# A change to a kernel

A Trainium2 kernel in raw Bass. Each change is traced through the code before it is run; then its result is given, and at the end why.

## The inputs

From the reference program:

~~~python
D_MODEL = 1024
BATCH = 1
SEQ = 2048
DEPTH = 2
DEC_BATCH = 1
DEC_SEQ = 64
PAST_LEN = 1024
CHUNK = 64
N_MIXERS = 2
E_A = D_MODEL
CONV_W = 31
CONV_STATE = CONV_W - 1
E_B = 2 * D_MODEL
H_B = 8
DH_B = E_B // H_B
SGU_CHUNK = 128
EPS = 1e-6
N_A = (DEPTH + 1) // 2
N_B = DEPTH // 2
kernel_name = "chunk_causal_conformer_gmlp_hybrid_step"
_drawn_inputs = setup_inputs
def setup_inputs(seed: int = 0) -> dict:
    key = jax.random.key(seed)
    ks = jax.random.split(key, 20)
    f32 = jnp.float32
    n = jax.random.normal
    return {
        "x_prompt": n(ks[0], (BATCH, SEQ, D_MODEL), f32),
        "x_sample": n(ks[1], (DEC_BATCH, DEC_SEQ, D_MODEL), f32),
        "state_conv": n(ks[2], (N_A, DEC_BATCH, CONV_STATE, E_A), f32) * 0.5,
        "pre_norm_g": 1.0 + 0.02 * n(ks[3], (DEPTH, D_MODEL), f32),
        "post_norm_g": 1.0 + 0.02 * n(ks[4], (DEPTH, D_MODEL), f32),
        "a_w_in": n(ks[5], (N_A, D_MODEL, 3 * E_A), f32) * D_MODEL ** -0.5,
        "a_conv_w": n(ks[6], (N_A, CONV_W, E_A), f32) * CONV_W ** -0.5,
        "a_conv_b": 0.02 * n(ks[7], (N_A, E_A), f32),
        "a_ln_g": 1.0 + 0.02 * n(ks[8], (N_A, E_A), f32),
        "a_ln_b": 0.02 * n(ks[9], (N_A, E_A), f32),
        "a_w_out": n(ks[10], (N_A, E_A, D_MODEL), f32) * E_A ** -0.5,
        "b_w_in": n(ks[11], (N_B, D_MODEL, 3 * E_B), f32) * D_MODEL ** -0.5,
        "b_ln_g": 1.0 + 0.02 * n(ks[12], (N_B, E_B), f32),
        "b_ln_b": 0.02 * n(ks[13], (N_B, E_B), f32),
        "b_w_s": n(ks[14], (N_B, H_B, SGU_CHUNK, SGU_CHUNK), f32) * SGU_CHUNK ** -0.5,
        "b_s_bias": 1.0 + 0.02 * n(ks[15], (N_B, H_B, SGU_CHUNK), f32),
        "b_w_out": n(ks[16], (N_B, E_B, D_MODEL), f32) * E_B ** -0.5,
    }
def setup_inputs(seed=0):
    import zlib
    import numpy as np
    out = dict(_drawn_inputs(seed))
    spreads = {}
    factors = {'post_norm_g': 2.692,
     'a_ln_g': 2.868,
     'a_ln_b': 3.126,
     'b_ln_g': 2.904,
     'b_ln_b': 2.776,
     'b_s_bias': 6.014}
    for name, (base, spread) in spreads.items():
        noise = np.random.default_rng([zlib.crc32(name.encode()), seed]).standard_normal(out[name].shape)
        drawn = base * np.exp(spread * noise) if base else spread * noise
        out[name] = __import__('jax').numpy.asarray(drawn.astype(out[name].dtype))
    for name, factor in factors.items():
        out[name] = (out[name] * factor).astype(out[name].dtype)
    return out
~~~

## The kernel

This version passes the check below. Parts that the changes do not touch are left out, as marked.

~~~python
from contextlib import ExitStack
import concourse.bass as bass
from concourse import mybir
P = 128
D = 1024
EA = 1024
EB = 2048
N_PROMPT, N_SAMPLE = 2048, 64
NT = N_PROMPT + N_SAMPLE
TAPS = 31
EVEN, ODD = 16, 15
HIST = TAPS - 1
GROUPS = 8
KD = D // P
KB = EB // P
JA = EA // P
NTILES = 17
PADDED = HIST + N_PROMPT + HIST + N_SAMPLE
EPS = 1e-6
ORG = (0, 1024)
WIDTH = (1024, 1088)
TILES = (range(0, 8), range(8, 17))
CHUNKS = (((0, 512), (512, 512)), ((0, 364), (364, 364), (728, 360)))
NCH = (2, 3)
UNITS_A = 3 * JA
CONV_W = (1024, 1024 + HIST + N_SAMPLE)
NBLK = 2 * JA
AT_EVEN, AT_ODD = 1, 1 + EVEN
AT_Y0 = AT_ODD + ODD
AT_OVER, AT_BOTH = AT_Y0 + 1, AT_Y0 + 2
STEPS = AT_BOTH + EVEN
VW = 512
NQ = EB // VW
TH = tuple(w // 2 for w in WIDTH)
NG = (1, 2)
GW = tuple(t // n for t, n in zip(TH, NG))
SUBS = tuple(KB * n for n in NG)
KH = KD // 2
LEFT = {"M1": "A11", "M2": "A12", "M3": "S4", "M4": "A22", "M5": "S1", "M6": "S2", "M7": "S3"}
RIGHT = {"M1": "B11", "M2": "B21", "M3": "B22", "M4": "T4", "M5": "T1", "M6": "T2", "M7": "T3"}
SLOTS = ("T3", "B11", "T2", "T1", "B21")
# ... lines 42 to 57 stand in the diff
        steps[key] = (k, hi)
        for b in range(NBLK):
            if k <= STEPS * b + AT_Y0 - 1 < hi:
                read.setdefault(key, []).append(b)
            if k <= STEPS * b + STEPS - 1 < hi:
                ends.setdefault(key, []).append(b)
        k = hi
    assert k == NBLK * STEPS
    return steps, read, ends
def build(nc, x, wa_in, wa_out, wb_v, wb_uz, wb_out, hist, conv_w, chan_par, pre_g, post_g, b_gb, ws_t, s_bias,
          consts, y_out, conv_out, v_out):
    fp32 = mybir.dt.float32
    f32r = mybir.dt.float32r
    ALU = mybir.AluOpType
    ACT = mybir.ActivationFunctionType
    c_d = nc.dram_tensor("c_scratch", [JA, P, PADDED], fp32).ap()
    y_d = nc.dram_tensor("y_scratch", [NTILES, P, KD, P], fp32).ap()
    zs_d = nc.dram_tensor("silu_z_scratch", [NTILES, P, KD, P], fp32).ap()
    x1_d = nc.dram_tensor("x1_scratch", [NT, D], fp32).ap()
    v_d = nc.dram_tensor("v_scratch", [NT, EB], fp32).ap()
    s_d = nc.dram_tensor("s_scratch", [NTILES, P, KB, P], fp32).ap()
    ctx = ExitStack()
    with ctx:
        base = (nc.sbuf_base + 31) // 32 * 32
        top = nc.sbuf_usable_end // 32 * 32
# ... lines 83 to 217 left out
        for h, (b22, t4, b22_raw, t4_raw) in enumerate(((r1_at + 49152, r1_at + 53248, r1_at + 59392, m_at + 17920),
                                                        (r1_at + 46080, r1_at + 58880, r1_at + 30464, c_at + 17408))):
            QBh.append({n: at(o, f"{n}h{h}", [P, KH * P], f32r) for n, o in (("B22", b22), ("T4", t4))})
            QBl.append({n: at(o + 2048, f"{n}l{h}", [P, KH * P], f32r) for n, o in (("B22", b22), ("T4", t4))})
            B22r.append([at(w_at + 22528, f"B22r{h}0", [P, KH * P]), at(b22_raw, f"B22r{h}1", [P, KH * P])])
            T4r.append(at(t4_raw, f"T4r{h}", [P, KH * P]))
        def q_raw_of(h, b, j):
            if b in SLOTS:
                return QWr[:, SLOTS.index(b), 1, :]
            return {"B12": B12r, "B22": B22r[h][j % 2], "T4": T4r[h]}[b][:, :]
        QAh, QAl = [], []
        for h, sums in enumerate(((("S1", r1_at, r1_at + 8192), ("S2", r1_at + 32768, r1_at + 40960),
# ... lines 230 to 233 left out
            for i in range(2):
                for k in range(2):
                    part = (slice(None), slice(k * KH, (k + 1) * KH), slice(i * TH[h], (i + 1) * TH[h]))
                    hi[f"A{i + 1}{k + 1}"], lo[f"A{i + 1}{k + 1}"] = HBh[h][part], HBl[h][part]
# ... lines 238 to 240 left out
            hi["S4"], lo["S4"] = hi["A21"], lo["A21"]
# ... lines 242 to 244 left out
        SR = [{"S1": [(all_k, at(r1_at + 8192, "S1r0", [P, KH, TH[0]])[:, :, :])],
               "S2": [(all_k, at(r1_at + 40960, "S2r0", [P, KH, TH[0]])[:, :, :])],
               "S3": [(all_k, at(e_at, "S3r0", [P, KH, TH[0]])[:, :, :])],
               "S4": [(all_k, at(r2_at + KD * WIDTH[0] * 4, "S4r0", [P, KD, WIDTH[0]])[:, 0:KH, TH[0]:])]},
              {"S1": [(all_k, at(r1_at, "S1r1", [P, KH, TH[1]])[:, :, :])],
# ... lines 250 to 252 left out
               "S4": [(all_k, at(c_at + 8704, "S4r1", [P, KH, TH[1]])[:, :, :])]}]
# ... lines 254 to 317 left out
        def unit_a(n):
            return n // UNITS_A, n % UNITS_A // 3, n % 3
        a_pos, a_free, count = {}, [], {"sig": 0, "prod": 0, "zs": 0}
        a_order = [(n, c) for c in range(2) for n in range(3)]
        a_order += [(n, c) for n in range(3, 2 * UNITS_A) for c in range(NCH[n // UNITS_A])]
# ... lines 323 to 327 left out
        def a_end(n):
            return a_pos[n, NCH[n // UNITS_A] - 1] + 1
# ... lines 330 to 360 left out
        def q_split(h, b, j):
            i = SPLITS.index(b) if b in SPLITS else 0 if SLOTS.index(b) < 2 else 1
            return len(SPLITS) * (KB * h + j) + i + 1
        def q_summed(h, b, j):
            return len(SUMS) * (KB * h + j) + SUMS.index(b) + 1
        def q_arrived(h, b, j):
            return (u_raw + [q_raw])[("B11", "B21", "B12", "B22").index(b)], 16 * (KB * h + j + 1)
# ... lines 368 to 383 left out
        ADDED = [[("S1a", 0), ("S1b", 0), ("S1c", 0), ("S2a", 0), ("S2b", 0)]
                 + [(f"S3{c}", i) for c in "abc" for i in range(len(SR[h]["S3"]))]
                 + [(f"S4{c}", 0) for c in "abc"] for h in range(2)]
        SPLIT = [[("S2", 0), ("S1", 0), ("S3", 0), ("S4", 0)],
                 [("S2", 0), ("S3", 0), ("S3", 1), ("S1", 0), ("S4", 0)]]
# ... lines 389 to 430 left out
        def _(sp):
# ... lines 432 to 435 left out
            def a_load(n):
                if n >= 3:
                    sp.wait_ge(a_mm, a_end(n - 3))
                sp.dma_start(kp(raw[n % 3]), wa_in[n % UNITS_A, :, :]).then_inc(a_raw[n % 3], 16)
# ... lines 440 to 449 left out
            def c_loads(key):
                for b in conv_read.get(key, []):
                    if b + 1 < NBLK:
                        c_load(b + 1)
            def wo_load(h, k):
                if k == 0 and h == 0:
                    sp.wait_ge(a_mm, a_end(UNITS_A - 1))
# ... lines 457 to 469 left out
            def o_load_z(t):
# ... lines 471 to 473 left out
                if t == 1:
                    sp.wait_ge(a_mm, a_end(2 * UNITS_A - 1))
# ... lines 476 to 486 left out
            def o_loads(h):
# ... lines 488 to 490 left out
                if h == 0:
                    sp.wait_ge(a_mm, a_end(2 * UNITS_A - 1))
# ... lines 493 to 515 left out
            def q_load(h, b, j):
                if j > 0:
                    if b == "B12":
                        sp.wait_ge(q_sum, q_summed(h, "T3", j - 1))
# ... lines 520 to 523 left out
                if b == "B22" and j > 1:
                    sp.wait_ge(u_lo, q_split(h, "B22", j - 2))
                if b == "B22" and j == 1:
# ... lines 527 to 532 left out
            def v_stage(h):
# ... lines 534 to 539 left out
                for b in ("B12", "B22", "B11", "B21"):
# ... lines 541 to 544 left out
                for q in range(NQ):
                    if 2 <= q + 1 < NQ:
                        v_load(h, q + 1)
                    for i in range(n):
                        if h == 0 and i < 8:
                            c_loads(("V", q, i))
# ... lines 551 to 566 left out
            def wb_load(h, i):
                k, last = K_ORDER[h][i], SUBS[h] - 1
                if h == 0 and k == 0:
                    sp.wait_ge(u_mm, q_mm(h, "M5", last))
                if h == 0 and k == 4:
                    sp.wait_ge(u_mm, q_mm(h, "M4", last))
                    sp.wait_ge(q_add, q_added(h, "C21", last))
                if h == 1 and k == 5:
                    sp.wait_ge(u_mm, q_mm(h, "M7", last))
                if h == 1 and k == 0:
                    sp.wait_ge(u_mm, q_mm(h, "M5", last))
                if h == 1 and k == 3:
                    sp.wait_ge(u_mm, q_mm(h, "M3", last))
                if h == 1 and k == 6:
                    sp.wait_ge(u_mm, q_mm(h, "M4", last))
                    sp.wait_ge(u_mu, q_gated(h, 1, KB - 1))
                sp.dma_start(rawb[k // 8][:, k % 8, :], wb_out[k * P:(k + 1) * P, :]).then_inc(w_raw[k], 16)
            def s_load(t, part=1):
                h, i = half_of(t), t - TILES[half_of(t)][0]
                ks, done = slice(0, KB), b_lds[t % 2]
                if i == 0 and part == 0:
                    ks = slice(0, EARLY)
                    sp.wait_ge(u_sst, 16 * KB * h + 16 * (h + 1) * EARLY)
                    sp.wait_ge(u_mm, q_mm(h, "M7", SUBS[h] - 1))
                if i == 0 and part == 1:
                    ks, done = slice(EARLY, KB), b_ldp
                    sp.wait_ge(u_sst, u_stored(h))
                if i == 1:
                    sp.wait_ge(u_mev, KB * (h + 1))
                    if h == 1:
                        sp.wait_ge(u_vst, 16 * KB)
                if i >= 2:
                    sp.wait_ge(o_main, bi(t) - 1)
                sp.dma_start(st7[t % 2][:, ks, 0:rows(t)], s_d[t, :, ks, 0:rows(t)]).then_inc(done, 16)
            def b_load_x(t):
                if t >= 2:
                    sp.wait_ge(b_st[t % 2], 16 * (t // 2))
                sp.dma_start(x7[t % 2][0:rows(t), :], rows_of(x1_d, t)).then_inc(n1_ld[t % 2], 16)
            def q_stage(h):
                vt_load(h, 0)
                if h == 0:
                    sp.wait_ge(q_slo, s_split(h, "S3"))
                    sbb_load(h)
                for j in range(KB):
                    if j + 1 < KB:
                        for b in ("B12", "B22", "B11", "B21"):
                            q_load(h, b, j + 1)
                        vt_load(h, j + 1)
                    if h == 0:
                        for part in range(3):
                            c_loads(("U", j, part))
# ... lines 618 to 639 stand in the diff
                        o_load_y(10)
                if h == 0:
                    for k in range(KD):
                        wo_load(1, k)
            x_load(0)
            sp.dma_start(con[:, :], consts).then_inc(ld_con, 16)
            sp.dma_start(gpre[:, :], pre_g[0:1, :].to_broadcast([P, D])).then_inc(n1_g, 16)
            for t in range(1, 4):
                x_load(t)
            a_load(0)
            x_load(4)
            a_load(1)
            x_load(5)
            a_load(2)
            for t in range(6, 8):
                x_load(t)
            sp.dma_start(par[:, :], chan_par).then_inc(ld_par, 16)
            sp.dma_start(c_d[:, :, HIST + N_PROMPT:2 * HIST + N_PROMPT], hist).then_inc(ld_hist, 16)
            for t in range(8, 11):
                x_load(t)
            sp.wait_ge(n1_sc, 6)
            sp.dma_start(cw[:, :, :], conv_w).then_inc(ld_cw, 16)
            for n in range(2 * UNITS_A):
                if n + 3 < 2 * UNITS_A:
# ... lines 664 to 669 left out
                c_loads(("A", n))
# ... lines 671 to 686 left out
        def _(pool):
# ... lines 688 to 695 left out
            def c_store(b):
                h, j = b // JA, b % JA
                pool.wait_ge(a_prod, a_count(UNITS_A * h + 3 * j + 1, NCH[h] - 1))
# ... lines 699 to 702 left out
            def z_store(b):
                h, j = b // JA, b % JA
                pool.wait_ge(a_zs, a_count(UNITS_A * h + 3 * j + 2, NCH[h] - 1))
# ... lines 706 to 709 left out
            def y_stores(key):
                for b in conv_ends.get(key, []):
                    h, j = b // JA, b % JA
                    pool.wait_ge(a_conv, b + 1)
                    full, tail = tiled(y_d, h, j)
                    nc.gpsimd.dma_start(full, yc[:, 0:1024].rearrange("p (t n) -> p t n", n=P)).then_inc(a_yst, 16)
                    if h == 1:
                        nc.gpsimd.dma_start(tail, yc[:, 1024 + HIST:CONV_W[1]]).then_inc(a_yst, 16)
# ... lines 718 to 733 left out
            def v_stage(h):
                first, n = TILES[h][0], len(TILES[h])
                for q in range(NQ):
                    for i in range(n):
                        u, t = v_index(h, q, i), first + i
                        pool.wait_ge(v_gel, u + 1)
                        nc.gpsimd.dma_start(v_d[t * P:t * P + rows(t), q * VW:(q + 1) * VW], vb[u % 5][0:rows(t), :])\
                            .then_inc(v_st[u % 5], 16)
                        if h == 0:
                            y_stores(("V", q, i))
                pool.wait_ge(v_agg, first + n)
                s = slice(first, first + n)
                nc.gpsimd.tensor_scalar(vmv[:, s, 1], vmv[:, s, 1], EPS, None, ALU.add).then_inc(v_eps, 1)
                pool.wait_ge(v_eps, h + 1)
                nc.gpsimd.tensor_tensor(vrs[:, s], vmv[:, s, 1], half_neg[:, 0:n], ALU.pow).then_inc(v_rs, 1)
            def s_store(h, j):
                pool.wait_ge(u_mz, KB * h + j + 1)
                full, tail = tiled(s_d, h, j)
                nc.gpsimd.dma_start(full, m6[:, 0:1024].rearrange("p (t n) -> p t n", n=P)).then_inc(u_sst, 16)
                if h == 1:
                    nc.gpsimd.dma_start(tail, m6[:, 1024:1088]).then_inc(u_sst, 16)
            def u_stage(h):
                for j in range(KB):
                    if j >= 1:
                        s_store(h, j - 1)
                    if h == 1:
                        pool.wait_ge(u_vo, j + 1)
                        nc.gpsimd.dma_start(v_out[:, j * P:(j + 1) * P], vo[:, :]).then_inc(u_vst, 16)
                    if h == 0:
                        for part in range(3):
# ... lines 764 to 769 stand in the diff
                    pool.wait_ge(o_post, bi(t) + 1)
                    nc.gpsimd.dma_start(rows_of(y_out, t), x7[t % 2][0:rows(t), :]).then_inc(b_st[t % 2], 16)
                    if h == 0:
                        y_stores(("B", i))
                        if i in (5, 6):
                            ln_rsqrt(i + 3)
            nc.gpsimd.memset(half_neg[:, :], -0.5).then_inc(c_neg, 1)
            pool.wait_ge(c_neg, 1)
            for t in range(9):
                n1_rsqrt(t)
            for n in range(2 * UNITS_A):
                h, j, m = unit_a(n)
                for i in (2 * n, 2 * n + 1):
                    if 9 + i < NTILES:
                        n1_rsqrt(9 + i)
                if m == 1:
                    c_store(JA * h + j)
                if m == 2:
                    z_store(JA * h + j)
                y_stores(("A", n))
                if n in (44, 45):
                    ln_rsqrt(n - 44)
            pool.wait_ge(a_cst, c_stored(NBLK - 1))
            nc.gpsimd.dma_start(conv_out[:, :, 0, :], c_d[:, :, N_PROMPT:N_PROMPT + HIST].rearrange("j p n -> p j n"))\
# ... lines 794 to 811 left out
        def _(act):
# ... lines 813 to 828 left out
            def a_chunk(n, c):
# ... lines 830 to 842 left out
                if c == (1 if n < 3 else 0):
                    if 3 <= n + 2 < 2 * UNITS_A:
# ... lines 845 to 903 left out
            def v_stage(h):
# ... lines 905 to 915 left out
                for q in range(NQ):
                    for i in range(n):
                        if q + 1 < NQ and i < KD:
                            v_high(h, q + 1, i)
                        if q + 1 == NQ and i == 2:
                            q_high(h, SPLITS[0], 0)
                            q_high(h, SPLITS[1], 0)
                        if q + 1 == NQ and i == (5, 3)[h]:
                            s_high(h, "S2")
                        if h == 0 and q + 1 == NQ and i == 6:
                            s_high(h, "S1")
# ... lines 927 to 941 left out
            def q_high(h, b, j):
                if b == SPLITS[0]:
                    act.wait_ge(q_sum, q_summed(h, "T3", j))
                    act.wait_ge(*q_arrived(h, "B11", j))
                elif b == SPLITS[1]:
                    act.wait_ge(q_sum, q_summed(h, "T1", j))
                    act.wait_ge(*q_arrived(h, "B21", j))
                elif b == "B22":
                    act.wait_ge(*q_arrived(h, b, j))
                else:
                    act.wait_ge(q_sum, q_summed(h, b, j))
                if b in SPLITS[0:2]:
                    out, raw = QW[:, b, 0, :], QWr[:, b, 1, :]
                else:
                    out, raw = QBh[h][b][:, :], q_raw_of(h, b, j)
                    if j > 0:
                        act.wait_ge(u_mm, q_mm(h, {"B22": "M3", "T4": "M4"}[b], q_last(h, j - 1)))
                    else:
                        act.wait_ge(v_mm, V_DONE[h])
                        if h == 1:
                            act.wait_ge(q_slo, s_split(h, "S3"))
                nc.scalar.activation(out, raw, ACT.Copy).then_inc(u_hi, 1)
            def s_high(h, n):
                if (h, n) not in ((0, "S2"), (1, "S2"), (0, "S1")):
                    act.wait_ge(v_mm, V_DONE[h])
                step = {"S1": "S2b", "S2": "S2b", "S3": "S3c", "S4": "S4c"}[n]
                act.wait_ge(q_s, s_added(h, step, len(SR[h][n]) - 1))
                for ks, raw in SR[h][n]:
                    nc.scalar.activation(QAh[h][n][:, ks, :], raw, ACT.Copy).then_inc(q_shi, 1)
# ... lines 971 to 984 left out
            def copy_m7(h, sub):
                act.wait_ge(u_mm, q_mm(h, "M7", sub))
                if sub >= 2:
                    act.wait_ge(q_add, q_added(h, "C21", sub - 2))
                nc.scalar.activation(m7[h][sub % 2][:, :], PS[:, 4, 0:GW[h]], ACT.Copy).then_inc(q_copy, 1)
            def gelu_11(h, sub):
                j = sub // NG[h]
                act.wait_ge(u_mm, q_mm(h, "M2", sub))
                if j > 0:
                    act.wait_ge(u_mu, q_gated(h, 0, j - 1))
                if sub == 0:
                    act.wait_ge(v_mm, V_DONE[h])
                nc.scalar.activation(gu[h][:, q_cols(h, 0, sub)], PS[:, 0, 0:GW[h]], ACT.Gelu).then_inc(u_gel, 1)
            def gelu_21(h, sub):
                act.wait_ge(q_add, q_added(h, "C21", sub))
                c = gu[h][:, q_cols(h, 1, sub)]
                nc.scalar.activation(c, c, ACT.Gelu).then_inc(u_gel, 1)
            def silu_22(h, sub):
                act.wait_ge(q_add, q_added(h, "C22", sub))
                c = sz[:, q_cols(h, 1, sub)]
                nc.scalar.activation(c, c, ACT.Silu).then_inc(u_silu, 1)
            def silu_12(h, sub):
                j = sub // NG[h]
                act.wait_ge(u_mm, q_mm(h, "M3", sub))
                if j > 0:
                    act.wait_ge(u_mz, KB * h + j)
                if sub == 0:
                    act.wait_ge(v_bn, V_DONE[h])
                    for s, v in enumerate(v_stored(h)):
                        act.wait_ge(v_st[s], v)
                nc.scalar.activation(sz[:, q_cols(h, 0, sub)], PS[:, 3, 0:GW[h]], ACT.Silu).then_inc(u_silu, 1)
            def q_stage(h):
                last = SUBS[h] - 1
                s_high(h, "S3")
                copy_ab(h, 0)
# ... lines 1020 to 1034 stand in the diff
                    if first:
                        q_high(h, SPLITS[1], j)
                    copy_ab(h, sub)
                    copy_m7(h, sub)
                    if h == 0:
                        v_norm(j)
                    silu_12(h, sub - 1)
                    if first:
                        q_high(h, "B22", j)
                        q_high(h, "T4", j)
# ... lines 1045 to 1054 stand in the diff
                b_high(h, 0)
# ... lines 1056 to 1061 stand in the diff
                act.wait_ge(*wb_arrived(h, k))
                nc.scalar.activation(Wbh[k // 8][:, k % 8, :], rawb[k // 8][:, k % 8, :], ACT.Copy).then_inc(b_hi, 1)
            def t_high(t, part=1):
                h, i = half_of(t), t - TILES[half_of(t)][0]
                ks = slice(0, KB)
                if i == 0 and part == 0:
                    ks = slice(0, EARLY)
                    act.wait_ge(u_mm, q_mm(h, "M5", SUBS[h] - 1))
                if i == 0 and part == 1:
                    ks = slice(EARLY, KB)
                    act.wait_ge(b_ldp, 16 * (h + 1))
                else:
                    act.wait_ge(b_lds[t % 2], 16 * (t // 2 + 1))
                if i >= 2:
                    act.wait_ge(o_main, bi(t) - 1)
                n = rows(t)
                nc.scalar.activation(s7h[t % 2][:, ks, 0:n], st7[t % 2][:, ks, 0:n], ACT.Copy).then_inc(b_sh, 1)
            def b_square(t):
                act.wait_ge(o_main, bi(t) + 1)
                if t > TILES[half_of(t)][0]:
                    act.wait_ge(o_sq, bi(t))
                if t > TILES[half_of(t)][0] + 1:
                    act.wait_ge(o_r2, bi(t) - 1)
                n, s = rows(t), t % 2
                b = b_pair(t)
# ... lines 1087 to 1096 stand in the diff
                    b_square(t)
                    if i + 2 < n:
                        t_high(t + 2)
                    if h == 0 and i == 5:
                        o_silu(8)
                    if h == 0 and i == 6:
                        for k in range(KD):
                            wo_high(1, k)
                            if k == 1:
                                o_high(8)
                            if k == 3:
                                o_silu(9)
            n1_square(0)
            n1_square(1)
            for t in range(8):
                n1_high(t)
                if t in (1, 3, 5):
                    a_high(t // 2)
                if t + 2 < 9:
                    n1_square(t + 2)
            for n, c in a_order:
                a_chunk(n, c)
                if c < NCH[1] - 1:
                    continue
# ... lines 1121 to 1136 left out
        def _(dve):
# ... lines 1138 to 1197 left out
            def fill(key):
                conv_steps(*steps_at.get(key, (0, 0)))
            def a_chunk(n, c):
# ... lines 1201 to 1203 left out
                k0, k1 = steps_at.get(("A", n), (0, 0))
                conv_steps(k0 + (k1 - k0) * c // NCH[h], k0 + (k1 - k0) * (c + 1) // NCH[h])
                if c == (1 if n < 3 else 0):
                    if 3 <= n + 2 < 2 * UNITS_A:
# ... lines 1208 to 1304 left out
            def v_stage(h):
# ... lines 1306 to 1317 left out
                for q in range(NQ):
                    for i in range(n):
# ... lines 1320 to 1326 left out
                        if h == 0 and i < 8:
                            fill(("V", q, i))
# ... lines 1329 to 1371 left out
            def u_mixed(h, j):
                dve.wait_ge(u_add, KB * h + j + 1)
                if j >= 1:
                    dve.wait_ge(u_sst, 16 * j if h == 0 else 16 * KB + 32 * j)
                b, g1 = MIX, par[:, P_BG + j:P_BG + j + 1]
                dve.wait_ge(u_mix, KB * h + j + 1)
                if h == 1:
                    nc.vector.scalar_tensor_tensor(out=m6[:, 1024:1088], in0=PS[:, 5, 0:N_SAMPLE], scalar=g1,
                                                   in1=addj[:, 0:N_SAMPLE], op0=ALU.mult, op1=ALU.add)
                nc.vector.scalar_tensor_tensor(
                    out=m6[:, 0:1024].rearrange("p (a n) -> p a n", n=P),
                    in0=banks(b).rearrange("p (a n) -> p a n", n=P), scalar=g1,
                    in1=addj[:, :].unsqueeze(1).to_broadcast([P, 8, P]), op0=ALU.mult, op1=ALU.add).then_inc(u_mev, 1)
            def q_add_up(h, b, j):
                if b == "T3":
                    dve.wait_ge(*q_arrived(h, "B22", j))
                    dve.wait_ge(*q_arrived(h, "B12", j))
                    if j > 0:
                        dve.wait_ge(u_mm, q_mm(h, "M7", q_last(h, j - 1)))
                    one_in, two_in, op = "B22", "B12", ALU.subtract
                if b == "T2":
                    dve.wait_ge(*q_arrived(h, "B11", j))
                    dve.wait_ge(q_sum, q_summed(h, "T3", j))
                    if j > 0:
                        dve.wait_ge(u_mm, q_mm(h, "M6", q_last(h, j - 1)))
                    one_in, two_in, op = "T3", "B11", ALU.add
                if b == "T1":
                    dve.wait_ge(q_sum, q_summed(h, "T2", j))
                    if j > 0:
                        dve.wait_ge(u_mm, q_mm(h, "M5", q_last(h, j - 1)))
                    one_in, two_in, op = "B22", "T2", ALU.subtract
                if b == "T4":
                    dve.wait_ge(*q_arrived(h, "B21", j))
                    if j > 0:
                        dve.wait_ge(u_lo, q_split(h, "T4", j - 1))
                    one_in, two_in, op = "B21", "T2", ALU.subtract
                nc.vector.tensor_tensor(q_raw_of(h, b, j), q_raw_of(h, one_in, j), q_raw_of(h, two_in, j), op)\
                    .then_inc(q_sum, 1)
            def q_low(h, b, j):
                dve.wait_ge(q_sum, q_summed(h, "T2" if b == SPLITS[0] else "T4", j))
                dve.wait_ge(u_hi, q_split(h, b, j))
                if b in SPLITS[0:2]:
                    out, raw, hi = QW[:, b, 1, :], QWr[:, b, 1, :], QW[:, b, 0, :]
                else:
                    out, raw, hi = QBl[h][b][:, :], q_raw_of(h, b, j), QBh[h][b][:, :]
                split_low(out, raw, hi, u_lo)
            def s_add(h, step):
                n = step[0:2]
                first = {"S1a": ("A21h", "A22h", ALU.add), "S2a": ("S1", "A11h", ALU.subtract),
                         "S3a": ("A11h", "A21h", ALU.subtract), "S4a": ("A12h", "S2h", ALU.subtract)}
                more = {"S1b": ("A21l", ALU.add), "S1c": ("A22l", ALU.add), "S2b": ("A11l", ALU.subtract),
                        "S3b": ("A11l", ALU.add), "S3c": ("A21l", ALU.subtract), "S4b": ("A12l", ALU.add),
                        "S4c": ("S2l", ALU.subtract)}
                def part(name, ks):
                    if name == "S1":
                        return SR[h]["S1"][0][1]
                    return (QAh if name[-1] == "h" else QAl)[h][name[0:-1]][:, ks, :].bitcast(fp32)
                for i, (ks, raw) in enumerate(SR[h][n]):
                    if step == "S1a":
                        dve.wait_ge(v_mm, v_index(h, NQ - 1, 0))
                    if step == "S2a":
                        dve.wait_ge(q_s, s_added(h, "S1c"))
                    if step == "S4a":
                        dve.wait_ge(q_shi, s_split(h, "S2"))
                        if h == 0:
                            dve.wait_ge(v_mm, V_DONE[h])
                            dve.wait_ge(q_s, s_added(h, "S3c"))
                    if step == "S4c":
                        dve.wait_ge(q_slo, s_split(h, "S2"))
                    if step in first:
                        one_in, two_in, op = first[step]
                        one, two = part(one_in, ks), part(two_in, ks)
                    else:
                        two_in, op = more[step]
                        dve.wait_ge(q_s, s_added(h, f"{n}{chr(ord(step[2]) - 1)}", i))
                        one, two = raw, part(two_in, ks)
                    nc.vector.tensor_tensor(raw, one, two, op).then_inc(q_s, 1)
# ... lines 1449 to 1452 left out
            def q_ahead(h, i):
                if i == 0:
                    q_add_up(h, "T3", 0)
                    s_add(h, "S1a")
                if h == 1 and i == 0:
                    s_add(h, "S1b")
                if i == 1:
                    q_add_up(h, "T2", 0)
                    q_add_up(h, "T1", 0)
                    s_add(h, "S1c" if h else "S1b")
                if h == 1 and i == 1:
                    s_add(h, "S2a")
                if i == 2:
                    q_add_up(h, "T4", 0)
                    s_add(h, "S2b" if h else "S1c")
                if h == 1 and i == 2:
                    s_add(h, "S3a")
                if i == 3:
                    q_low(h, SPLITS[0], 0)
                    q_low(h, SPLITS[1], 0)
                if h == 0:
                    if i == 3:
                        s_add(h, "S2a")
                    if i == 4:
                        s_add(h, "S2b")
                    if i == 5:
                        s_add(h, "S3a")
                        s_low(h, "S2")
                    if i == 6:
                        s_add(h, "S3b")
                        s_low(h, "S1")
                    if i == 7:
                        s_add(h, "S3c")
                else:
                    if i == 4:
                        s_low(h, "S2")
                        s_add(h, "S3b")
                    if i == 5:
                        s_add(h, "S3c")
                        s_add(h, "S4a")
                    if i == 6:
                        s_add(h, "S4b")
                        s_add(h, "S4c")
# ... lines 1496 to 1504 left out
                    .then_inc(q_add, 1)
            def add_21(h, sub):
                j = sub // NG[h]
                dve.wait_ge(u_mm, q_mm(h, "M4", sub))
                if j > 0:
                    dve.wait_ge(u_mu, q_gated(h, 1, j - 1))
                nc.vector.tensor_tensor(gu[h][:, q_cols(h, 1, sub)], PS[:, 1 + sub % 2, 0:GW[h]], m7[h][sub % 2][:, :],
                                        ALU.add).then_inc(q_add, 1)
            def q_gate_u(h, part, j):
                c = slice(part * TH[h], (part + 1) * TH[h])
                dve.wait_ge(u_gel, q_gel(h, ("C11", "C21")[part], q_last(h, j)))
                dve.wait_ge(u_mev, KB * h + j + 1)
                nc.vector.tensor_tensor(m6[:, c], m6[:, c], gu[h][:, c], ALU.mult).then_inc(u_mu, 1)
            def q_gate_z(h, j):
                dve.wait_ge(u_silu, q_silu(h, "C12", q_last(h, j)))
                dve.wait_ge(u_mu, q_gated(h, 1, j))
                c = slice(0, WIDTH[h])
                nc.vector.tensor_tensor(m6[:, c], m6[:, c], sz[:, c], ALU.mult).then_inc(u_mz, 1)
            def q_stage(h):
                first, last = TILES[h][0], SUBS[h] - 1
                s_low(h, "S3")
                if h == 0:
                    dve.wait_ge(v_rs, 1)
                    nc.vector.scalar_tensor_tensor(out=vneg[:, :], in0=vmv[:, 0:8, 0], scalar=-1.0, in1=vrs[:, 0:8],
# ... lines 1529 to 1541 stand in the diff
                        if h == 1:
                            u_mixed(h, j - 1)
                        add_22(h, p)
                        q_add_up(h, "T1", j)
                        q_add_up(h, "T4", j)
                        if h == 0:
                            u_mixed(h, j - 1)
# ... lines 1549 to 1555 stand in the diff
                        add_21(h, p)
                        q_low(h, "B22", j)
# ... lines 1558 to 1564 stand in the diff
                        q_gate_u(h, 1, j - 1)
                        q_gate_z(h, j - 1)
                    fill(("U", j, 2) if h == 0 else None)
                    if h == 1:
                        add_22(h, 2 * j)
                        v_norm(j)
                        u_add_bias(h, j)
                        if j + 1 < KB:
                            q_add_up(h, "T3", j + 1)
                        add_21(h, 2 * j)
# ... lines 1575 to 1586 stand in the diff
            def b_low(h, i):
                k = K_ORDER[h][i]
                dve.wait_ge(b_hi, KB * h + i + 1)
                split_low(Wbl[k // 8][:, k % 8, :], rawb[k // 8][:, k % 8, :], Wbh[k // 8][:, k % 8, :], b_lo)
            def t_low(t, part=1):
                dve.wait_ge(b_sh, b_split(t, part))
                i, n = t % 2, rows(t)
                ks = slice(0, KB)
                if t == TILES[half_of(t)][0]:
                    ks = (slice(0, EARLY), slice(EARLY, KB))[part]
                split_low(s7l[i][:, ks, 0:n], st7[i][:, ks, 0:n], s7h[i][:, ks, 0:n], b_sl)
            def b_gain(t):
                n = rows(t)
                if t > 0:
                    dve.wait_ge(o_post, bi(t))
                dve.wait_ge(o_sq, bi(t) + 1)
                nc.vector.tensor_tensor(t7[0:n, :], banks(b_pair(t))[0:n, :], gpb[0:n, :], ALU.mult).then_inc(o_pm, 1)
            def b_post_norm(t):
                n, s = rows(t), t % 2
                dve.wait_ge(o_r2, bi(t) + 1)
                dve.wait_ge(o_pm, bi(t) + 1)
                dve.wait_ge(n1_ld[s], 16 * (x_loads(s) + t // 2 + 1))
                nc.vector.scalar_tensor_tensor(out=x7[s][0:n, :], in0=t7[0:n, :], scalar=r27[0:n, s:s + 1],
# ... lines 1610 to 1620 stand in the diff
                    if h == 0 and i == n - 1:
                        for k in range(KD):
                            wo_low(1, k)
                    b_gain(t)
                    b_post_norm(t)
                    k0, k1 = steps_at.get(("B", i), (0, 0)) if h == 0 else (0, 0)
                    conv_steps(k0, min(k0 + 5, k1))
                    if i + 2 < n:
                        t_low(t + 2)
                    conv_steps(min(k0 + 5, k1), k1)
                    if h == 0 and 4 <= i < 7:
                        o_step(1, i - 7)
            nc.vector.memset(vmv[:, :, :], 0.0).then_inc(v_zero, 1)
            dve.wait_ge(n1_g, 16)
            n1_scale(0)
            n1_scale(1)
            for t in range(8):
                n1_low(t)
                if t in (1, 3, 5):
                    a_low(t // 2)
                if t + 2 < 9:
                    n1_scale(t + 2)
            for i, n in ((0, HIST), (CONV_W[0] + HIST, 2), (CONV_W[1] + HIST, 2)):
                nc.vector.memset(cp[:, i:i + n], 0.0).then_inc(c_pad, 1)
# ... lines 1645 to 1663 left out
        def _(pe):
# ... lines 1665 to 1678 left out
            def a_chunk(n, c):
                h, s = n // UNITS_A, n % 3
# ... lines 1681 to 1689 left out
                if n == UNITS_A and c == 0:
# ... lines 1691 to 1719 left out
            def n2_transpose(t):
# ... lines 1721 to 1723 left out
                if t == 0:
                    pe.wait_ge(a_zs, a_count(2 * UNITS_A - 1, 2))
# ... lines 1726 to 1900 left out
            def b_first_tiles(h):
                first, last_sub = TILES[h][0], SUBS[h] - 1
                steps = []
                for i in range(KB):
                    steps += [(first, i)] + [(first + 1, i - LAG)] * (i >= LAG)
                steps += [(first + 1, i) for i in range(KB - LAG, KB)]
                for t, i in steps:
# ... lines 1908 to 1913 left out
                    if t == first and i == EARLY:
# ... lines 1915 to 2033 left out
~~~

## The check

Each version is built for the chip and then run in the instruction-level simulator with its race detector on. The run must end, and the outputs must be finite and agree with the reference within bounds. A version can fail by a data race, a semaphore race, a deadlock, NaN or inf, wrong values, a read of memory that it has not written, or a refusal by the build. The simulator fills memory that was never written with NaN and refuses most reads of bytes that still belong to an earlier tile.

## Change 1, to the kernel above

~~~diff
--- before.py
+++ after.py
@@ -42,16 +42,16 @@
 SPLITS = (slice(0, 2), slice(2, 5), "B22", "T4")
 SUMS = ("T3", "T2", "T1", "T4")
 K_ORDER = (tuple(range(KB)), (5, 0, 1, 2, 3, 4, 6, 7) + tuple(range(8, KB)))
-EARLY, LAG = 14, 10
+EARLY, LAG = 14, 14
 P_CONVB, P_LNG, P_LNB, P_BG, P_BB = 0, 8, 16, 24, 40
 NPAR = 56
 def rows(t):
     return N_SAMPLE if t == NTILES - 1 else P
 def conv_plan():
-    room = [(("A", n), 6 if n < 6 else 7 if n >= 44 else 11 if n < 24 else 12) for n in range(4, 2 * UNITS_A - 2)]
+    room = [(("A", n), 6 if n < 6 else 7 if n >= 44 else 11 if n < 15 else 12) for n in range(4, 2 * UNITS_A - 2)]
     room += [(("V", q, i), 3 if q == 0 else 5) for q in range(NQ - 1) for i in range(8)]
     room += [(("U", j, part), 3) for j in range(KB) for part in range(3)]
-    room += [(("B", t), 20) for t in range(5)]
+    room += [(("B", -1), 16)] + [(("B", t), 21) for t in range(4)]
     steps, read, ends, k = {}, {}, {}, 0
     for key, n in room:
         hi = min(k + n, NBLK * STEPS)
@@ -618,22 +618,24 @@
             def b_stage(h):
                 first, n = TILES[h][0], len(TILES[h])
                 s_load(first, 0)
-                for i in range(10):
+                for i in range(KB):
                     wb_load(h, i)
-                s_load(first, 1)
-                s_load(first + 1)
-                for i in range(10, KB):
-                    wb_load(h, i)
+                    if i == 11:
+                        s_load(first, 1)
+                    if i == 13:
+                        s_load(first + 1)
                 sp.dma_start(gpb[:, :], post_g[1:2, :].to_broadcast([P, D])).then_inc(b_g, 16)
                 b_load_x(first)
                 b_load_x(first + 1)
+                if h == 0:
+                    c_loads(("B", -1))
                 for i in range(n):
                     if i + 2 < n:
                         s_load(first + i + 2)
                         b_load_x(first + i + 2)
                     if h == 0:
                         c_loads(("B", i))
-                    if h == 0 and i == 4:
+                    if h == 0 and i == 3:
                         o_load_y(8)
                         o_load_z(8)
                         o_load_y(9)
@@ -764,6 +766,8 @@
                             y_stores(("U", j, part))
                 s_store(h, KB - 1)
             def b_stage(h):
+                if h == 0:
+                    y_stores(("B", -1))
                 for i, t in enumerate(TILES[h]):
                     pool.wait_ge(o_sq, bi(t) + 1)
                     rsqrt(ss7[:, t % 2:t % 2 + 1], r27[:, t % 2:t % 2 + 1], rows(t), o_eps2, o_r2, bi(t) + 1)
@@ -1020,15 +1024,20 @@
                 if h == 1:
                     s_high(h, "S1")
                 copy_bc(h, 0)
-                copy_m7(h, 0)
-                gelu_11(h, 0)
                 if h == 0:
+                    q_high(h, "B22", 0)
+                    q_high(h, "T4", 0)
                     v_norm(0)
-                s_high(h, "S4")
-                q_high(h, "B22", 0)
-                q_high(h, "T4", 0)
-                if h == 0:
+                    gelu_11(h, 0)
+                    copy_m7(h, 0)
                     q_high(h, SPLITS[0], 1)
+                    s_high(h, "S4")
+                else:
+                    copy_m7(h, 0)
+                    gelu_11(h, 0)
+                    s_high(h, "S4")
+                    q_high(h, "B22", 0)
+                    q_high(h, "T4", 0)
                 for sub in range(1, last + 1):
                     j, first = sub // NG[h], sub % NG[h] == 0
                     silu_22(h, sub - 1)
@@ -1045,10 +1054,10 @@
                     if sub % NG[h] == NG[h] - 1 and j + 1 < KB:
                         q_high(h, SPLITS[0], j + 1)
                     copy_bc(h, sub)
+                    if h == 0:
+                        gelu_21(h, sub - 1)
                     if sub == last:
                         t_high(TILES[h][0], 0)
-                    if h == 0:
-                        gelu_21(h, sub - 1)
                     gelu_11(h, sub)
                     if h == 1:
                         gelu_21(h, sub - 1)
@@ -1056,6 +1065,7 @@
                 silu_22(h, last)
                 b_high(h, 1)
                 silu_12(h, last)
+                b_high(h, 2)
                 gelu_21(h, last)
             def b_high(h, i):
                 k = K_ORDER[h][i]
@@ -1087,10 +1097,11 @@
                 square_mean(t7b[0:n, :], banks(b)[0:n, :], ss7[0:n, s:s + 1], o_sq)
             def b_stage(h):
                 first, n = TILES[h][0], len(TILES[h])
-                for i in range(2, KB):
+                for i in range(3, KB):
                     b_high(h, i)
-                    if i == 9:
+                    if i == 11:
                         t_high(first, 1)
+                    if i == 13:
                         t_high(first + 1)
                 for i in range(n):
                     t = first + i
@@ -1529,13 +1540,21 @@
                                                    op0=ALU.mult, op1=ALU.mult).then_inc(v_neg, 1)
                 if h == 1:
                     s_low(h, "S1")
+                if h == 0:
+                    s_add(h, "S4a")
+                    s_add(h, "S4b")
                 u_sums(h)
                 if h == 0:
-                    for c in "abc":
-                        s_add(h, f"S4{c}")
+                    q_low(h, "B22", 0)
+                    q_low(h, "T4", 0)
+                    q_add_up(h, "T3", 1)
+                    q_add_up(h, "T2", 1)
+                    q_low(h, SPLITS[0], 1)
+                    s_add(h, "S4c")
                 s_low(h, "S4")
-                q_low(h, "B22", 0)
-                q_low(h, "T4", 0)
+                if h == 1:
+                    q_low(h, "B22", 0)
+                    q_low(h, "T4", 0)
                 for j in range(KB):
                     if j > 0:
                         p = q_last(h, j - 1)
@@ -1549,7 +1568,7 @@
                         q_low(h, SPLITS[1], j)
                         q_gate_u(h, 0, j - 1)
                     fill(("U", j, 0) if h == 0 else None)
-                    if h == 0 and j + 1 < KB:
+                    if h == 0 and 0 < j < KB - 1:
                         q_add_up(h, "T3", j + 1)
                     fill(("U", j, 1) if h == 0 else None)
                     if j > 0:
@@ -1558,7 +1577,7 @@
                         q_low(h, "T4", j)
                     if h == 0:
                         u_add_bias(h, j)
-                        if j + 1 < KB:
+                        if 0 < j < KB - 1:
                             q_add_up(h, "T2", j + 1)
                             q_low(h, SPLITS[0], j + 1)
                     if j > 0:
@@ -1575,12 +1594,13 @@
                         if j + 1 < KB:
                             q_add_up(h, "T2", j + 1)
                             q_low(h, SPLITS[0], j + 1)
-                u_mixed(h, KB - 1)
                 add_22(h, last)
                 t_low(first, 0)
+                b_low(h, 0)
+                u_mixed(h, KB - 1)
                 q_gate_u(h, 0, KB - 1)
-                b_low(h, 0)
                 b_low(h, 1)
+                b_low(h, 2)
                 add_21(h, last)
                 q_gate_u(h, 1, KB - 1)
                 q_gate_z(h, KB - 1)
@@ -1610,11 +1630,14 @@
                                                in1=x7[s][0:n, :], op0=ALU.mult, op1=ALU.add).then_inc(o_post, 1)
             def b_stage(h):
                 first, n = TILES[h][0], len(TILES[h])
-                for i in range(2, KB):
+                for i in range(3, KB):
                     b_low(h, i)
-                    if i == 9:
+                    if i == 11:
                         t_low(first, 1)
+                    if i == 13:
                         t_low(first + 1)
+                if h == 0:
+                    fill(("B", -1))
                 dve.wait_ge(b_g, 16 * (h + 1))
                 for i in range(n):
                     t = first + i
~~~

### Trace

1. The diff, in order.
 - Constants: `LAG` 10→14, and the `conv_plan` room.
 - SP `b_stage`: order of `wb_load`, `s_load`; `c_loads(("B", -1))`; the `o_load` group moves from i=4 to i=3.
 - Pool: `y_stores(("B", -1))`.
 - ACT `q_stage`, h=0: `q_high` B22/T4, `v_norm`, `gelu_11`, `copy_m7`, `q_high(SPLITS[0], 1)`, `s_high("S4")` reordered. The last `gelu_21` and `t_high` swap, and `b_high(h, 2)` moves earlier.
 - ACT and DVE `b_stage`: range from 3, with `t_*` at 11 and 13.
 - DVE `q_stage`: S4 sums split, T3(1), T2(1) and low SPLITS[0](1) hoisted, tail reordered. `fill(("B", -1))` is added.

2. Does the convolution plan still cover its steps? `AT_EVEN`=1, `AT_ODD`=17, `AT_Y0`=32, `AT_BOTH`=34, `STEPS`=50, so 800 are needed. A units: 2·6 + 9·11 + 29·12 + 2·7 = 473. V: 24+80 = 104, giving 577. U: 48·3 = 144, giving 721. B(-1): 737. B(0..2): 758, 779, 800. B(3) is empty. The assert `k == NBLK * STEPS` holds.

3. Are all keys served? Block 14's read (step 731) falls in ("B",-1). SP has `c_loads(("B", -1))`, and DVE runs `fill(("B", -1))` before block 15 starts at step 750 in ("B",0). Block 14 ends at 749 in B(0) and block 15 at 799 in B(2); both are met by Pool's loop. No block ends in B(-1), so that Pool call issues nothing.

4. Can Pool and DVE now wait on each other over `yc`? In U, Pool reaches `y_stores(("U", j, part))` only after `s_store(h, j-1)`, hence after DVE's `q_gate_z(j-1)`. Block 11 ends at 599: formerly 599−568=31, j=3 part 1; now 599−577=22, j=2 part 1. Nine steps is exactly one j, so every block has the same place within its trip. In B(0), DVE runs `b_post_norm` before the steps, so Pool's `o_post` wait is met before its y store. In A, block 8 ends at offset 2 of unit 43, of kind m=1, so Pool first waits for the last `a_prod`. Formerly block 5 ended in unit 31, also m=1, with steps 300 and 301 in chunk 1. The step that waits for the store is left out; those counts show it is not at offset 0 or 1 unless the product runs ahead. A later place such as `AT_Y0` leaves whole units of slack.

5. U's first c load moves: block 11's read, 581, is j=0 part 1. SP issues the q loads of j=1 and `vt_load(0,1)` first, then waits. DVE before that fill needs only B22(1), B12(1), B11(1), all already issued. No T3(2) is asked for in j=0 now. The SP wait cannot close a cycle there on printed lines.

6. DVE, h=0 prefix counts. `q_sum`: T3,T2,T1,T4 of j=0, then T3(1),T2(1), then T1(1): same sequence as `q_summed`. `u_lo`: B22=3, T4=4, SPLITS[0](1)=5, as `q_split` gives. `u_hi` keeps 3,4,5 on ACT. `q_s`: S4a,b,c still in order. The loop's `0 < j < KB - 1` skips only the hoisted j=0, and j=15 was skipped already.

7. Is there a cycle through S4? DVE now does T3(1), waiting for M7(0), then T2(1), waiting for M6(0), before S4c; M3 needs S4. ACT formerly ran `copy_m7(0)` and `gelu_11(0)`, the waits for M7 and M2, ahead of `s_high("S4")`; both therefore precede M3 on PE. M6 feeds the copied sums; `copy_bc` comes ahead too, though its wait line is left out. Should M2 follow M4 on PE, M4 needs T4's high and low. ACT now issues both high parts before `gelu_11`, and DVE does `q_low("T4", 0)` before T3(1). Then ACT's `q_high(SPLITS[0],1)` needs T3(1), which does not need S4. The cycle stays open. The extra wait of B22's load at j=1 is left out.

8. In-place slots: raw and low share index 1 of `QWr`/`QW`. T3(1) overwrites T3's low after M7(0); T2(1) overwrites slot 2 after M6(0); low SPLITS[0](1) follows T2(1), which has read T3 and B11 raw. These are covered by the same waits as before. S4's halves overwrite A21, whose readers S1a, S1b, S3a, S3c are earlier in `q_s`. S4a itself waits for `V_DONE`.

9. B22/T4 high parts before S4: their targets start at r1_at+49152. S2's raw part ends at 40960+4·512·4=49152, so there is no overlap. `act.wait_ge(v_mm, V_DONE[h])` protects the old V operands, and it now stands before `v_norm(0)` as well.

10. Tail. `b_low(h,0)` precedes `u_mixed(15)`. Its high part follows `gelu_11(last)`, whose waits are M2(last) and `q_gated(h,0,14)`, both met; the load needs M5(last). `silu_22(last)` needs `add_22(last)`, already issued. `b_low(h,2)` precedes `add_21(last)`: `b_high(h,2)` follows `silu_12(last)`, needing M3(last) and `u_mz` 15. The third weight load is k=2 for h=0 and k=1 for h=1; neither needs C21. No hang: the C21 wait begins only with k=4 in h=0.

11. Memory in the tail: `b_high(h,2)` no longer follows `gelu_21(last)`, so it can run beside the first of the last gates, `q_gate_u(h, 0, KB - 1)`. `Wbh`'s place is left out. The load of k=2 already runs after M5 alone, and the explicit C21 guard starts at k=4, which suggests the low k rows are free. It is not proof.

12. SP order: `wb_load` i=10 and 11 now precede the `u_stored(h)` wait. For h=0 they follow M5, M4 and C21; for h=1 also `q_gated(h,1,15)`. Would `rawb[1]` rows 2 and 3 overlap `m6` or `sz`? The addresses are left out; rows 0 and 1 were already loaded at this point. i=12,13 still follow `s_load(first,1)`. ACT/DVE order matches: part 1 after 11, next tile after 13, keeping `b_sh` order.

13. PE with LAG 14: first-tile steps 0..13 alone, then (first,14),(second,0),(first,15),(second,1), then 2..15: 16 each. Part 1 is ready after low 11 and the second tile after low 13, both before low 14. Accumulation order in each tile is unchanged.

14. The `o_load` group at i=3: the last conv step and y store are at B(2), so the data exists; formerly both were at 4. `s_load` and `b_load_x` up to tile 5 are already issued, so b-stage work can continue while SP waits.

15. Weighing: no certain fault emerges. The riskiest new accesses are weight rows 10 and 11 loaded before the store wait, and `b_high(h,2)` beside `q_gate_u(h, 0, KB - 1)`. What printed lines close them is `sp.wait_ge(u_mm, q_mm(h, "M5", last))` with the k=4 and k=6 guards. If the forecast is wrong, a data race there would be the likely form. A pass is expected.

Verdict before the run: it passes the check (chance of passing: 73 in 100).

### Result

The version passed the check. It also gave the right result on a Trainium2 chip.

## Why change 1 passed

A near version deadlocked:

~~~text
DeadlockException: Deadlock detected!
simulate(): machine quiescent with 7 timeline(s) still parked — deadlock:
  Core 0: DVE waits for ACT, ACT waits for DVE.
  Core 0: DVE is stuck at I-6586 (TensorTensor, kernel.py:1147): u_hi (Sem210) is 3 and must be >= 5. ACT I-2671 (Activation, kernel.py:967) would add 1, but comes 2 instructions after I-2668, where ACT is stuck; 124 more instructions would add to it.
  Core 0: ACT is stuck at I-2668 (Activation, kernel.py:974): q_s (Sem237) is 10 and must be >= 11. DVE I-6589 (TensorTensor, kernel.py:1456) would add 1, but comes 2 instructions after I-6586, where DVE is stuck; 14 more instructions would add to it.
[cut]
~~~

From that version to this one:

~~~diff
--- before.py
+++ after.py
@@ -1026,14 +1026,17 @@
                 copy_bc(h, 0)
                 if h == 0:
+                    q_high(h, "B22", 0)
+                    q_high(h, "T4", 0)
                     v_norm(0)
                     gelu_11(h, 0)
                     copy_m7(h, 0)
                     q_high(h, SPLITS[0], 1)
+                    s_high(h, "S4")
                 else:
                     copy_m7(h, 0)
                     gelu_11(h, 0)
-                s_high(h, "S4")
-                q_high(h, "B22", 0)
-                q_high(h, "T4", 0)
+                    s_high(h, "S4")
+                    q_high(h, "B22", 0)
+                    q_high(h, "T4", 0)
                 for sub in range(1, last + 1):
                     j, first = sub // NG[h], sub % NG[h] == 0
@@ -1543,4 +1546,6 @@
                 u_sums(h)
                 if h == 0:
+                    q_low(h, "B22", 0)
+                    q_low(h, "T4", 0)
                     q_add_up(h, "T3", 1)
                     q_add_up(h, "T2", 1)
@@ -1548,6 +1553,7 @@
                     s_add(h, "S4c")
                 s_low(h, "S4")
-                q_low(h, "B22", 0)
-                q_low(h, "T4", 0)
+                if h == 1:
+                    q_low(h, "B22", 0)
+                    q_low(h, "T4", 0)
                 for j in range(KB):
                     if j > 0:
~~~

The place most easily broken is DVE's hoisted `q_low(h, SPLITS[0], 1)`, which now precedes `s_add(h, "S4c")`. It waits for `u_hi` at `q_split` = 4·1+0+1 = 5. The first two increments come from the j=0 slot splits, so B22(0), T4(0) and SPLITS[0](1) must supply 3, 4 and 5.

In the near version ACT ran `q_high(h, SPLITS[0], 1)`, which brought `u_hi` to 3, and then `s_high(h, "S4")`. That waits for S4c, the 11th `q_s` increment: 5 for S1/S2, 3 for S3, 3 for S4. DVE issues S4c after the low split, so `q_s` stayed at 10 and `u_hi` at 3. These are the message's values: "is 3 and must be >= 5" and "is 10 and must be >= 11".

In this version ACT runs `q_high(h, "B22", 0)` and `q_high(h, "T4", 0)` first, and S4's high part after SPLITS[0](1). `u_hi` reaches 5 without S4, DVE reaches S4c, and ACT goes on.

DVE's `q_low` for B22 and T4 moved in front as well, so `u_lo` 3, 4, 5 name the splits that `q_split` means. In the near version its third increment would have come from SPLITS[0](1).

The rule comes from the code's in-order counters and the message.

The trace in hindsight. The forecast was right. Steps 6 and 7 decided it: "u_hi keeps 3,4,5 on ACT" and T3(1) "does not need S4". They never state that DVE's wait for 5 stands before S4c, `q_s` 11, which is the pair in the near run. Step 15 ranks the weight loads and `b_high(h,2)` as riskiest instead.

Step 10: "the load needs M5(last)" is false for h=1. Its first weight is k=5, which waits for M7(last). There "u_mz 15" is also wrong: KB·h+j gives 31.

Steps 4, 5, 7, 11 and 12 leave something to left-out lines; in step 7, "M6 feeds the copied sums" is a guess. The result settles the doubts of 11 and 12 for this version: the detector reported no race there, and the chip's result was right.

To carry over. When work counted on a shared semaphore is hoisted on one engine, list every earlier increment that its wait value includes. Then check that the other engine can issue all of them before any wait on work that now follows the hoisted instruction.
